# Transformer block with stick-breaking and sparse attention, gated mixing and squared-ReLU feed-forward

A Trainium2 kernel in raw Bass, and a series of changes to it. Each change is traced through the code, then its result is given.

The kernel is written with explicit semaphores: one instruction stream per engine, SBUF tensors placed by byte offset, and regions reused by placing several tensors at one offset. Weight panels stream through a ring of four; the scalar engine rounds each into a high part, another engine subtracts to get the low part, and the tensor engine multiplies the parts into eight PSUM banks. Each bank has a `full` and a `free` semaphore, and `claim`, `filled`, `result` and `emptied` count its uses. In the stick-breaking part, each of the `H` heads clamps, exponentiates and takes logarithms of its logits in `ew[h % 4]`, splits the result into `sp_h[h % 2]` and `sp_l[h % 4]`, and `stick_sums` accumulates suffix sums onto the logits still in the banks. `stick_weights` then writes the exponentials of those banks back into `ew[h % 4]`, with `zc`, `ze`, `zl`, `zs`, `zh`, `zlo` and `c_acc` ordering the steps within and across engines.

## The inputs

The reference program's inputs, by name, type and shape:

~~~text
x: float32 [1, 512, 1024]
norm_attn: float32 [1, 1024]
w_in: float32 [1, 1024, 4888]
rel_bias: float32 [32, 8]
cmp_k_pe: float32 [1, 32, 64]
cmp_k_w1: float32 [1, 2048, 256]
cmp_k_b1: float32 [1, 256]
cmp_k_w2: float32 [1, 256, 64]
cmp_v_pe: float32 [1, 32, 64]
cmp_v_w1: float32 [1, 2048, 256]
cmp_v_b1: float32 [1, 256]
cmp_v_w2: float32 [1, 256, 64]
w_up_nsa: float32 [1, 512, 1024]
w_up_sb: float32 [1, 512, 1024]
w_out: float32 [1, 1024, 1024]
norm_mlp: float32 [1, 1024]
w_ff1: float32 [1, 1024, 4096]
w_ff2: float32 [1, 4096, 1024]
norm_final: float32 [1024]
~~~

## The kernel

This version passes the check below. Parts that the changes do not touch are left out, as marked.

~~~python
import math
from contextlib import ExitStack
import numpy as np
import concourse.bass as bass
from concourse import mybir
F32 = mybir.dt.float32
F32R = mybir.dt.float32r
BF16 = mybir.dt.bfloat16
U32 = mybir.dt.uint32
ALU = mybir.AluOpType
ACT = mybir.ActivationFunctionType
AX = mybir.AxisListType
P = 128
T = 512
D = 1024
KT = D // P
RT = T // P
DH = 64
H = 8
G = 2
HG = H // G
PAIRS = 4
CL, CS = 32, 16
NC = (T - CL) // CS + 1
CM = 256
CI = CL * DH // P
NB = T // 64
TOPK = 4
BUCKETS = 32
FT = 4 * D // P
QF = 4
EPS = 1e-6
ALL = slice(0, P)
GROUP = [slice(0, DH), slice(DH, P)]
HALF = [slice(0, T // 2), slice(T // 2, T)]
BIG = 1e30
FORCE = 1e4
P_CK, P_CV, P_V, P_KS, P_KW, P_QN = 0, 1, 2, 4, 5, 6
P_SV, P_SQK, P_GM = 10, 14, 22
P_UP = P_GM + 16
P_OUT = P_UP + 8
P_FF = P_OUT + 8
FF_ORDER = [(1, 0), (1, 1), (2, 0), (1, 2), (2, 1), (1, 3), (2, 2), (2, 3)]
NPANEL = P_FF + 8 * len(FF_ORDER)
RING = 4
GM_IN_ATT = 12
GM_SB = 4
UNITS = PAIRS * 2 * G * RT
SB_BEFORE = [24, 8] + [12] * 6
SB_BEHIND = [12, 4] + [0] * 6
NS_AHEAD = 8
NS_LAST = 9
NS_PRODUCTS = [0, 0, 24 - NS_AHEAD] + [2, 4, 3, 4, 4, 4, 3, 4] * 7 + [2, 4, 3, 4, 4] + [8, 6, 4, 0, 0]
def gate_steps():
    steps, made = {}, NS_AHEAD
    for i, n in enumerate(NS_PRODUCTS):
        made += n
        while len(steps) < made // 24:
            steps[len(steps)] = i + 1
    return {i: [GM_SB + 1 + j for j in steps if steps[j] == i] for i in steps.values()}
CMP_TRANSPOSE = [0, 2, 5, 7]
def bank_plan():
    order = [(("pan", 0), 0), (("pan", 1), 1), (("v", 0), 2), (("v", 1), 3), ("rms", 6), ("vec0", 7), (("v", 2), 4),
             ("vec1", 6), (("v", 3), 5), ("rcol", 7), (("pan", 4), 0), (("pan", 5), 1), ("dt", 6),
# ... lines 65 to 96 left out
USE = bank_plan()
GATE_STEPS = gate_steps()
# ... lines 99 to 112 left out
def later_use(name, i):
    b, use = USE[name]
    bi, per_i = USE[name[:-1] + (name[-1] + RING,)]
    assert b == bi
    return [b, use + (per_i - use) * i]
def ff_use(stage, n, q, i):
    b, use = USE[("ff", stage, n)]
    bq, per_q = USE[("ff", stage + 2, n)]
    bi, per_i = USE[("ff", stage, n + RING)]
    assert b == bq == bi
    return [b, use + (per_q - use) * q + (per_i - use) * i]
def unit(u):
    run, r = divmod(u, RT)
    p, bg = divmod(run, 2 * G)
    return p, bg // G, bg % G, r, run
def block_kernel(nc, xT, panels, w_gn, norms, rel_bias, pe, w1, b1, w2, onehot, cst, outT):
    with ExitStack() as ctx:
        top = [nc.sbuf_base + (-nc.sbuf_base) % 64]
        fence = ctx.enter_context(nc.sbuf_tensor("arena", [P, (nc.sbuf_usable_end - top[0] - 256) // 4], F32))
        limit = nc.sbuf_usable_end
        def place(name, shape, dt=F32, at=None):
            size = int(np.prod(shape[1:])) * (2 if dt == BF16 else 4)
            size += (-size) % 64
            start = top[0] if at is None else at
            if at is None:
                top[0] += size
            assert start + size <= limit, (name, start + size - limit)
            return nc.alloc_sbuf_tensor_at(name, shape, dt, offset=start)
        def sem(name):
            return ctx.enter_context(nc.semaphore(name))
# ... lines 143 to 216 left out
        c_e = place("c_e", [P, G, NB, TOPK], at=at_gm + 14016)
        c_k = place("c_k", [P, G, NB], at=at_gm + 14272)
        w1s = [place("w1k", [P, CI, CM], at=at_g), place("w1v", [P, CI, CM], at=at_sbk)]
        sqt = place("sqt", [P, 2, T], at=at_sbq)
        sqs = place("sqs", [P, T], at=at_sbq + 4096)
        dts = place("dts", [55, H, P], at=at_sbq + 6144)
        relx = place("relx", [BUCKETS + 1, H], at=at_sbq + 10240)
        pes = place("pes", [P, 2, CI], at=at_sbq + 10304)
        b1s = place("b1s", [P, CM], at=at_sbq + 10496)
        w2k = place("w2k", [P, 2, 2, DH], at=at_sbq + 12544)
        w2v = place("w2v", [P, 2, DH], at=at_sbq + 13568)
        cstb = place("cstb", [P, 2 * P + 2 * T], at=at_sbv)
        gns = place("gns", [P, KT, 3 * H], at=at_sbv + 5632)
        VW = 2 * P + 3 * H
        vw_h = place("vw_h", [P, KT, VW], F32R, at=at_q)
        vw_l = place("vw_l", [P, KT, VW], F32R, at=at_q + 4 * KT * VW)
        kd1 = place("kd1", [P, 2, T], F32R, at=tmp_at)
        sq_odd[1] = place("sq_odd1", [P, T], F32R, at=tmp_at)
        KOFF = [0, T, 2 * T, T + 3 * P]
        KLEN = [T - P * k for k in range(RT)]
        SBW = 2 * T + 2 * P
        behind_gm = at_gm + 2048 * GM_SB
        at_ew = [at_g, at_g + 5120, at_g + 10240, behind_gm + 5120]
        ew = [place(f"ew{i}", [P, SBW], at=at_ew[i]) for i in range(4)]
        sp_h = [place(f"sp_h{i}", [P, SBW], F32R, at=behind_gm + 10240 * (1 - i)) for i in range(2)]
        sp_l = [place(f"sp_l{i}", [P, SBW], F32R, at=at_ew[i]) for i in range(4)]
        ns = [place(f"ns{i}", [P, T], at=at_odd + 2048 * i) for i in range(4)]
        ptp = [place(f"pt{i}", [P, RT + 1, T], at=at_sbk + 10240 * i) for i in range(2)]
        def probs(run, k):
            if run % 2 == 0:
                return ptp[run // 2 % 2][:, k, P * k:T]
            return ptp[run // 2 % 2][:, RT - k, 0:T - P * k]
        def probs_tile(run, r):
            t = ptp[run // 2 % 2]
            if run % 2 == 0:
                return t[:, 0:r + 1, P * r:P * r + P]
            last = t[:, RT, P * r:P * r + P]
            return bass.AP(last.tensor, last.offset, [list(last.ap[0]), [-(T + P), r + 1], [1, P]])
        gm2 = place("gm2", [P, 16 - GM_IN_ATT, T], at=at_g)
        mx = [place(f"mx{i}", [P, T], at=at_sbk + 16384 + 2048 * i) for i in range(4)]
        x_res = place("x_res", [P, KT, T], at=at_sbk)
        h2h = place("h2h", [P, KT, T], F32R, at=at_q)
        h2l = place("h2l", [P, KT, T], F32R, at=at_q + 16384)
        r_h = place("r_h", [P, 2 * 8, T], F32R, at=at_sbv)
        r_l = place("r_l", [P, 2 * 8, T], F32R, at=at_sbv + 32768)
        fin_sq = place("fin_sq", [P, 2, T], at=after_kept)
        fin_ss = place("fin_ss", [P, T], at=after_kept + 4096)
        bank = [ctx.enter_context(nc.psum_tensor(f"bank{i}", [P, T], F32)) for i in range(8)]
        full = [sem(f"bank{i}_full") for i in range(8)]
        free = [sem(f"bank{i}_free") for i in range(8)]
        def where(name):
            return name if isinstance(name, list) else USE[name]
        def claim(eng, name):
            b, n = where(name)
            if not (isinstance(n, int) and n == 0):
                eng.wait_ge(free[b], n)
            return bank[b]
        def filled(ins, name):
            ins.then_inc(full[where(name)[0]], 1)
        def result(eng, name):
            b, n = where(name)
            eng.wait_ge(full[b], n + 1)
            return bank[b]
        def emptied(ins, name):
            ins.then_inc(free[where(name)[0]], 1)
        def stored(eng, name):
            b, n = where(name)
            eng.wait_ge(free[b], n + 1)
        x_in = [sem(f"x_in{i}") for i in range(KT)]
        small_in, table_in, cst_in, gn_in, cmp_in = sem("norms_in"), sem("bias_table_in"), sem("constants_in"), sem("gate_weights_in"), sem("cmp_weights_in")
# ... lines 287 to 305 left out
        r_pos, r_sc, r_hi, r_lo = sem("relu"), sem("relu_squared"), sem("r_hi"), sem("r_lo")
        y_sq, y_ss, rs3, y_fin = sem("y_squared"), sem("y_sqsum"), sem("rstd3_ready"), sem("y_final")
        vf = nc.dram_tensor("bias_by_distance", [H, 2 * T], F32, kind="Internal").ap()
        def gate_tile(i):
            return gm[:, i, :] if i < GM_IN_ATT else gm2[:, i - GM_IN_ATT, :]
        SB_A = [(0, 0, T), (1, T, 2 * T), (2, 2 * T, SBW)]
        def stick_pv_done(eng, h):
            result(eng, ("osb", h // 2))
        def sparse_pv_done(eng, run):
            p, br = divmod(run // 2, 2)
            if br:
                result(eng, ("ons", p))
            else:
                eng.wait_ge(s_pv, p + 1)
        def token_pairs(eng, i):
            stored(eng, ("pan", i))
            for g in range(G):
                src = ckv[64 * g:64 * g + 64, i, :]
                eng.dma_start(x2[i][0:64, g, :], src).then_inc(x2_in[i], 16)
                eng.dma_start(x2[i][64:128, g, 0:T - 1], src[:, 1:T]).then_inc(x2_in[i], 16)
        block = ctx.enter_context(nc.Block())
        @block.sync
        def _(sp):
            def panel(p, i=0):
                if p >= RING:
                    sp.wait_ge(w_used, p - RING + 1 + RING * i)
                sp.dma_start(wraw[p % RING][:], panels[p + RING * i].rearrange("p (k m) -> p k m", k=8)).then_inc(w_in[p % RING], 16)
            def panel_loop(first, last):
                rounds = (last - first) // RING
                with sp.Fori(0, rounds) as i:
                    for j in range(RING):
                        panel(first + j, i)
                for p in range(first + RING * rounds, last):
                    panel(p)
            for k in range(0, KT, 2):
                if k < 4:
                    sp.dma_start(wraw[0][:, 2 * k:2 * k + 4], panels[0].rearrange("p (k m) -> p k m", k=8)[:, 2 * k:2 * k + 4]).then_inc([first_in, w_in[0]][k // 2], 16)
                sp.dma_start(xs[:, k, :], xT[:, k, :]).then_inc(x_in[k], 16)
            panel(1)
            panel(2)
            panel(3)
            sp.dma_start(gns[:], w_gn).then_inc(gn_in, 16)
            sp.dma_start(relx[0:BUCKETS, :], rel_bias).then_inc(table_in, 16)
            sp.dma_start(oneh[:], onehot).then_inc(table_in, 16)
            sp.dma_start(ident[:], cst[:, 2 * P + 2 * T:3 * P + 2 * T]).then_inc(table_in, 16)
            sp.dma_start(pes[:], pe).then_inc(cmp_in, 16)
            sp.dma_start(b1s[:], b1).then_inc(cmp_in, 16)
            sp.dma_start(w2k[:, :, 0, :], w2[0]).then_inc(cmp_in, 16)
            sp.dma_start(w2k[:, :, 1, :], w2[0]).then_inc(cmp_in, 16)
            sp.dma_start(w2v[:], w2[1]).then_inc(cmp_in, 16)
            panel(RING)
            panel(RING + 1)
            for i in range(2):
                sp.dma_start(w1s[i][:], w1[i]).then_inc(cmp_in, 16)
            sp.dma_start(cstb[:], cst[:, 0:2 * P + 2 * T]).then_inc(cst_in, 16)
            sp.dma_start(tables[:], cst[:, 3 * P + 2 * T:]).then_inc(cst_in, 16)
            token_pairs(sp, 1)
            panel_loop(RING + 2, P_GM + GM_SB + 4)
            for q in range(PAIRS):
                stick_pv_done(sp, H - 1 if q >= 2 else H - 3)
                sp.dma_start(hank[:, q], bass.AP(vf.tensor, 3 * P + 2 * T * q, [[1, P], [HG * 2 * T, G], [1, T]])).then_inc(hank_in[q], 16)
            panel_loop(P_GM + GM_SB + 4, P_UP + RING)
            sparse_pv_done(sp, 4 * PAIRS - 1)
            for n in range(RING):
                sp.dma_start(x_res[:, 2 * n:2 * n + 2], xT[:, 2 * n:2 * n + 2, :]).then_inc(xres_in, 16)
                panel(P_UP + RING + n)
            panel_loop(P_UP + 2 * RING, NPANEL)
            for t in range(2):
                for n in range(KT):
                    sp.wait_ge(y_fin, KT * t + n + 1)
                    sp.dma_start(outT[:, n, HALF[t]], x_res[:, n, HALF[t]]).then_inc(out_sem, 16)
            sp.wait_ge(out_sem, 16 * 2 * KT)
        @block.gpsimd
        def _(pool):
            def low(p, i=0):
                s = p % RING
                pool.wait_ge(w_hi, p + 1 + RING * i)
                nc.gpsimd.tensor_tensor(wlo[:, s], wraw[s][:], whi[:, s].bitcast(F32), ALU.subtract).then_inc(w_lo, 1)
            for got, done, half in ((first_hi, first_lo, slice(0, 4)), (w_hi, w_lo, slice(4, 8))):
                pool.wait_ge(got, 1)
                nc.gpsimd.tensor_tensor(wlo[:, 0, half], wraw[0][:, half], whi[:, 0, half].bitcast(F32), ALU.subtract).then_inc(done, 1)
            low(1)
            for c in range(2):
                pool.wait_ge(w_hi, P_V + c + 1)
                nc.gpsimd.tensor_tensor(vw_l[:, :, P * c:P * c + P], wraw[P_V + c][:], vw_h[:, :, P * c:P * c + P].bitcast(F32), ALU.subtract).then_inc(w_lo, 1)
            low(4)
            rounds = (NPANEL - 1) // RING
            with pool.Fori(0, rounds - 1) as i:
                for p in range(RING + 1, 2 * RING + 1):
                    low(p, i)
            for p in range(RING * rounds + 1, NPANEL):
                low(p)
        @block.scalar
        def _(act):
            A = nc.scalar.activation
            def exp_and_ln():
                nc.scalar.preload_act_table_set("natural_log_exp_and_others")
# ... lines 403 to 406 left out
            def split(p):
                s = p % RING
                act.wait_ge(w_in[s], 16 * (p // RING + 1))
                if p >= RING:
                    result(act, panel_product(p - RING))
                A(whi[:, s], wraw[s][:], ACT.Copy).then_inc(w_hi, 1)
            def split_half(p, half):
                s = p % RING
                if half == 0:
                    act.wait_ge(w_in[s], 16 * (p // RING + 1))
                    result(act, panel_product(p - RING))
                ins = A(whi[:, s, 4 * half:4 * half + 4], wraw[s][:, 4 * half:4 * half + 4], ACT.Copy)
                if half == 1:
                    ins.then_inc(w_hi, 1)
            def split_next(stage, n, q, i):
                p = P_FF + 8 * stage + n + RING
                s = p % RING
                act.wait_ge(w_in[s], 16 * (p // RING + 1) + 16 * (4 * q + i))
                result(act, ff_use(stage, n, q, i))
                A(whi[:, s], wraw[s][:], ACT.Copy).then_inc(w_hi, 1)
            for k in range(KT):
                if k < 2:
                    act.wait_ge([first_in, w_in[0]][k], 16)
                    A(whi[:, 0, 4 * k:4 * k + 4], wraw[0][:, 4 * k:4 * k + 4], ACT.Copy).then_inc([first_hi, w_hi][k], 1)
                if k == 0:
                    act.wait_ge(small_in, 16)
                act.wait_ge(x_in[k], 16)
                A(hh[:, k], xs[:, k], ACT.Copy, scale=nrm[:, 0, k:k + 1]).then_inc(h_hi, 1)
            split(1)
            for c in range(2):
                act.wait_ge(w_in[P_V + c], 16)
                A(vw_h[:, :, P * c:P * c + P], wraw[P_V + c][:], ACT.Copy).then_inc(w_hi, 1)
            act.wait_ge(gn_in, 16)
            A(vw_h[:, :, 2 * P:VW], gns[:], ACT.Copy).then_inc(gn_split, 1)
            for k in range(KT):
                if k >= 2:
# ... lines 443 to 455 left out
            act.wait_ge(vec_out, 16)
            act.dma_start(dts[:], bass.AP(vf.tensor, 0, [[16, 55], [2 * T, H], [1, P]])).then_inc(dt_in, 16)
            nt = [0]
            def round_tmp(p, *parts):
                act.wait_ge(t_in, nt[0] + 1)
                b = bank[USE[("pan", p)][0]]
                for a, dst in parts:
                    ins = A(dst, b[a, :], ACT.Copy)
                ins.then_inc(t_hi, 1)
                nt[0] += 1
            def cmp_exp(r):
                act.wait_ge(c_sub, r + 1)
                A(c_p[:, r % 2, :, 0:NC], c_t[:], ACT.Exp, scale=-1.0).then_inc(c_exp, 1)
# ... lines 469 to 482 left out
            act.wait_ge(kc_cp, 1)
            A(kc[:, :, 0], kc32[:], ACT.Copy).then_inc(kc_split, 1)
            split(14)
            split(15)
# ... lines 487 to 490 left out
            def queries_twice(p):
                for o in range(2):
                    A(sq_odd[p % 2][GROUP[o]], sq_h[GROUP[1], p], ACT.Copy).then_inc(q_twice, 1)
                act.wait_ge(q_twice, 3 * p + 2)
                A(sq_h[GROUP[1], p], sq_h[GROUP[0], p], ACT.Copy).then_inc(q_twice, 1)
            for i in range(8):
                p, qk = divmod(i, 2)
                if qk:
                    round_tmp(P_SQK + i, *((GROUP[o], sk[o][GROUP[o], p]) for o in range(2)))
                else:
                    round_tmp(P_SQK + i, (ALL, sq_h[:, p]))
                if i == 3:
                    stored(act, ("pan", P_SQK))
                    queries_twice(0)
                if i in (1, 3):
                    cmp_exp(2 + i // 2)
                split(P_SQK + i + RING)
            def stick_weights(h):
                act.wait_ge(c_acc, h + 1)
                act.wait_ge(zlo, 3 * h + 3)
                for i, lo, hi in SB_A:
                    emptied(A(ew[h % 4][:, lo:hi], bank[3 * (h % 2) + i][:, 0:hi - lo], ACT.Exp), ("z", h, i))
            def stick_out_high(p):
                A(sq_h[:, p], result(act, ("osb", p))[:], ACT.Copy).then_inc(o_hi, 1)
            for h in range(H):
                w = ew[h % 4]
                if h % 2 == 1 and h >= 3:
                    stick_out_high((h - 3) // 2)
                for i, lo, hi in SB_A:
                    act.wait_ge(zc, 3 * h + i + 1)
                    A(w[:, lo:hi], w[:, lo:hi], ACT.Exp).then_inc(ze, 1)
                for i, lo, hi in SB_A:
                    act.wait_ge(ze, 3 * h + i + 1)
                    A(w[:, lo:hi], w[:, lo:hi], ACT.Ln, bias=onec[:], scale=1.0).then_inc(zl, 1)
                if h:
                    stick_weights(h - 1)
                for i, lo, hi in SB_A:
                    act.wait_ge(zs, 3 * h + i + 1)
                    A(sp_h[h % 2][:, lo:hi], w[:, lo:hi], ACT.Copy).then_inc(zh, 1)
                if h % 2 == 0 and h // 2 + 1 < PAIRS:
                    stored(act, ("pan", P_SQK + 7))
                    queries_twice(h // 2 + 1)
                if h == H - 1:
                    for g in range(G):
                        A(kd1[GROUP[g]], kn_h[GROUP[1]], ACT.Copy).then_inc(k_twice, 1)
                    act.wait_ge(k_twice, 2)
                    A(kn_h[GROUP[1]], kn_h[GROUP[0]], ACT.Copy).then_inc(k_twice, 1)
                if h % 2 == 1:
                    split(P_GM + h // 2 + RING)
            stick_weights(H - 1)
            for i in range(UNITS + 5):
                if i == 2:
                    stick_out_high(PAIRS - 1)
                if i < UNITS:
                    n = P * (unit(i)[3] + 1)
                    stored(act, ("s", i))
                    if i >= 4:
                        act.wait_ge(s_rec, i - 3)
                    A(ns[i % 4][:, 0:n], ns[i % 4][:, 0:n], ACT.Exp, scale=-1.0, bias=nmin[:, i % 4:i % 4 + 1],
                      accum_out=rsum[:, i % 4:i % 4 + 1]).then_inc(s_exp, 1)
                if i >= 5 and i % 6 in (5, 1) and i < UNITS:
                    split_half(P_GM + GM_SB + RING + (i - 5) // 6, i % 6 % 5)
                u = i - 3
                if 0 <= u < UNITS:
                    r, run = unit(u)[3:]
                    ps = result(act, ("t", u))
                    if run >= 4 and run % 2 == 0 and r == 0:
                        sparse_pv_done(act, run - 4)
                    emptied(A(probs_tile(run, r),
                              ps[:, 0:P * (r + 1)].rearrange("p (k t) -> p k t", k=r + 1), ACT.Copy), ("t", u))
                if i >= 16 and i % 16 == 4:
                    p = i // 16 - 1
                    A(qn[0][:, p], result(act, ("ons", p))[:], ACT.Copy).then_inc(o_hi, 1)
            for i in range(16):
                j = i // 2 + 8 * (i % 2)
                if i in (2, 6):
                    split(P_UP + 2 + i // 4)
                stored(act, ("gm", j))
                A(gate_tile(j), gate_tile(j), ACT.Sigmoid).then_inc(sig_done, 1)
            exp_and_ln()
            for n in range(KT):
                act.wait_ge(mxs, n + 1)
                A(hh[:, n], mx[2 * (n % 2)][:], ACT.Copy).then_inc(m_hi, 1)
                split(P_UP + n + RING)
            for n in range(KT):
                stored(act, ("out", n))
                A(h2h[:, n], x_res[:, n], ACT.Copy, scale=nrm[:, 1, n:n + 1]).then_inc(h2hi, 1)
                if n >= 2:
                    act.wait_ge(x_ss, n - 1)
                A(tmp[:, n % 2], x_res[:, n], ACT.Square).then_inc(x_sq, 1)
                split(P_OUT + n + RING)
            ps = result(act, "rms2")
            emptied(A(rstd_b[:], ps[:], ACT.Ln, bias=epsc[:], scale=1.0 / D), "rms2")
            stored(act, "rms2")
            A(rstd_b[:], rstd_b[:], ACT.Exp, scale=-1.0).then_inc(rs2, 1)
            def hidden_high(n, nr, row):
                act.wait_ge(r_sc, nr + 1)
                A(r_h[:, row], tmp[:, n % 2], ACT.Copy).then_inc(r_hi, 1)
            for n in range(8):
                split(P_FF + n + RING)
# ... lines 591 to 602 left out
            for n in range(4):
                split(P_FF + 8 * 7 + n + RING)
                stored(act, ("ff", 7, n))
                if n >= 2:
                    act.wait_ge(y_ss, n - 1)
                A(fin_sq[:, n % 2], x_res[:, n], ACT.Square).then_inc(y_sq, 1)
            for t in range(2):
                c = HALF[t]
                for n in range(4):
                    stored(act, ("end", t, n))
                    act.wait_ge(y_ss, 4 * t + n + 3)
                    A(fin_sq[:, n % 2, c], x_res[:, 4 + n, c], ACT.Square).then_inc(y_sq, 1)
                ps = result(act, ("rms3", t))
                if t == 0:
# ... lines 617 to 621 left out
        def _(dve):
            V = nc.vector
# ... lines 624 to 631 left out
            for k in range(KT):
                dve.wait_ge(h_hi, k + 1)
                V.scalar_tensor_tensor(out=hl[:, k], in0=xs[:, k], scalar=nrm[:, 0, k:k + 1], in1=hh[:, k].bitcast(F32),
                                       op0=ALU.mult, op1=ALU.subtract).then_inc(h_lo, 1)
            dve.wait_ge(gn_split, 1)
            V.tensor_tensor(vw_l[:, :, 2 * P:VW], gns[:], vw_h[:, :, 2 * P:VW].bitcast(F32), ALU.subtract).then_inc(gn_split, 1)
            for k in range(KT):
                dve.wait_ge(sq_done, k + 1)
                if k == 0:
                    V.tensor_copy(sqs[:], sqt[:, 0]).then_inc(sqs_done, 1)
                else:
                    dve.wait_ge(sqs_done, k)
                    V.tensor_tensor(sqs[:], sqs[:], sqt[:, k % 2], ALU.add).then_inc(sqs_done, 1)
            def bias_half(i):
                ps = result(dve, f"vec{i}")
                emptied(V.tensor_copy(vec[:, T * i:T * i + T], ps[0:H, :]), f"vec{i}")
# ... lines 648 to 657 left out
            def values(name, i, dst, width):
                ps = result(dve, name)
                for a in range(2):
                    r = 2 * i + a
                    ins = V.tensor_scalar(dst[r], ps[:, width * a:width * a + width], rcol[:, r:r + 1], None, ALU.mult)
                emptied(ins, name)
# ... lines 664 to 670 left out
            for i in range(2):
                dve.wait_ge(x2_in[i], 16 * 4)
                for g in range(G):
# ... lines 674 to 676 left out
                    V.tensor_tensor(bm[i][:, :, 32 * g:32 * g + NC], view,
                                    pes[:, i, :].unsqueeze(2).to_broadcast([P, CI, NC]), ALU.add).then_inc(bm_done, 1)
            dve.wait_ge(gate_st, 1)
            V.tensor_scalar(gate[:], gate[:], 1.0, None, ALU.add).then_inc(gate_st, 1)
            dve.wait_ge(gate_st, 2)
            V.reciprocal(gate[:], gate[:]).then_inc(gate_st, 1)
# ... lines 683 to 685 left out
            def evac(name, scale, *parts):
                i = nt[0]
                nt[0] += 1
                ps = result(dve, name)
                V.scalar_tensor_tensor(out=ps[:], in0=ps[:], scalar=scale, in1=rstd_b[:],
                                       op0=ALU.mult, op1=ALU.mult).then_inc(t_in, 1)
                dve.wait_ge(t_in, i + 1)
                dve.wait_ge(t_hi, i + 1)
                for a, lo, hi in parts:
                    ins = V.tensor_tensor(lo, ps[a, :], hi.bitcast(F32), ALU.subtract)
                emptied(ins, name)
            def evac_queries(j):
                evac(("pan", P_QN + j), -DH ** -0.5, *((GROUP[g], qn[g][GROUP[1 - g], j], qn[g][GROUP[g], j]) for g in range(G)))
# ... lines 699 to 711 left out
            V.tensor_copy(negtri[:], cstb[:, 0:P]).then_inc(cast_done, 1)
            V.tensor_scalar(negones[:], ident[:], 0.0, -1.0, ALU.mult, ALU.add).then_inc(cast_done, 1)
            V.tensor_copy(diag_r[:], cstb[:, P:2 * P]).then_inc(cast_done, 1)
            V.tensor_copy(ident_r[:], ident[:]).then_inc(cast_done, 1)
# ... lines 716 to 722 left out
            dve.wait_ge(kc_split, 1)
            V.tensor_tensor(kc[:, :, 1], kc32[:], kc[:, :, 0].bitcast(F32), ALU.subtract).then_inc(kc_split, 1)
            def cmp_scores(r):
                dview = dmat[:, :, 30 + 8 * r - NC + 1:30 + 8 * r + 1][:, :, ::-1]
                if r:
                    dve.wait_ge(c_exp, r)
                ps = result(dve, ("cs", r))[:].rearrange("p (h a c) -> p h a c", h=H, a=2)
                V.tensor_tensor(c_t[:], ps[:, :, 0, 0:NC], dview, ALU.add).then_inc(c_bias, 1)
                dve.wait_ge(c_bias, r + 1)
                emptied(V.tensor_tensor(c_t[:], ps[:, :, 1, 0:NC], c_t[:], ALU.add), ("cs", r))
                stored(dve, ("cs", r))
                V.tensor_reduce(c_m[:, 0, :], c_t[:], AX.X, ALU.min).then_inc(c_min, 1)
                dve.wait_ge(c_min, r + 1)
                V.tensor_tensor(c_t[:], c_t[:], c_m[:, 0, :].unsqueeze(2).to_broadcast([P, H, NC]), ALU.subtract).then_inc(c_sub, 1)
            sel = [0]
            def step(ins):
                sel[0] += 1
                ins.then_inc(c_link, 1)
                dve.wait_ge(c_link, sel[0])
            def cmp_probs(r):
# ... lines 743 to 767 left out
                step(V.tensor_reduce(c_k[:], c_e[:], AX.X, ALU.max))
                V.tensor_scalar(c_k[:], c_k[:], -BIG, BIG, ALU.mult, ALU.add).then_inc(c_pready, 1)
            def ct_read(r):
                ps = result(dve, ("ct", r))
                ins = V.tensor_copy(pct[:, :, P * r:P * r + P], ps[:, 0:2 * P].rearrange("p (g t) -> p g t", g=G))
                if r >= 2:
                    ins = V.tensor_copy(maskT[0:2 * NB, r - 2, :], ps[0:2 * NB, 2 * P:3 * P])
                emptied(ins, ("ct", r))
# ... lines 776 to 778 left out
            def sb_values(i):
                values(("sv", i), i % 2, [sv[:, r, 2 * P * (i // 2):2 * P * (i // 2) + 2 * P] for r in range(RT)], 2 * P)
# ... lines 781 to 802 left out
            def gate_logit(i):
                if i == GM_SB:
                    dve.wait_ge(c_acc, H)
                emptied(V.tensor_tensor(gate_tile(i), result(dve, ("gm", i))[:], rstd_b[:], ALU.mult), ("gm", i))
            def o_low(name, hi, lo, n):
                ps = result(dve, name)
                dve.wait_ge(o_hi, n + 1)
                emptied(V.tensor_tensor(lo, ps[:], hi.bitcast(F32), ALU.subtract), name)
            for h in range(H):
                w, b = ew[h % 4], 3 * (h % 2)
                if h >= 4:
                    stick_pv_done(dve, h - 4)
                for i, lo, hi in SB_A:
                    result(dve, ("z", h, i))
                    V.tensor_scalar(w[:, lo:hi], bank[b + i][:, 0:hi - lo], 40.0, None, ALU.min).then_inc(zc, 1)
                if h % 2 == 1 and h >= 3:
                    o_low(("osb", (h - 3) // 2), sq_h[:, (h - 3) // 2], sq_l[:, (h - 3) // 2], (h - 3) // 2)
                if h == 0:
                    ct_read(3)
                if h % 2 == 0:
                    gate_logit(h // 2)
                for i, lo, hi in SB_A:
                    dve.wait_ge(zl, 3 * h + i + 1)
                    V.tensor_tensor(w[:, lo:hi], bank[b + i][:, 0:hi - lo], w[:, lo:hi], ALU.max).then_inc(zs, 1)
                for i, lo, hi in SB_A:
                    dve.wait_ge(zh, 3 * h + i + 1)
                    V.tensor_tensor(sp_l[h % 4][:, lo:hi], w[:, lo:hi], sp_h[h % 2][:, lo:hi].bitcast(F32), ALU.subtract).then_inc(zlo, 1)
            gate_logit(GM_SB)
            for i in range(UNITS + 5):
                if i == 2:
                    o_low(("osb", PAIRS - 1), sq_h[:, PAIRS - 1], sq_l[:, PAIRS - 1], PAIRS - 1)
                if i < UNITS:
                    p, br, g, r, run = unit(i)
                    n = P * (r + 1)
                    ps = result(dve, ("s", i))
                    if i % (UNITS // PAIRS) == 0:
                        dve.wait_ge(hank_in[p], 16)
                    if i >= 4:
                        result(dve, ("t", i - 4))
                    emptied(V.tensor_tensor_reduce(ns[i % 4][:, 0:n], ps[:, 0:n], hank[:, p, g, 0:n][:, ::-1], 1.0, 3.0e38,
                                                   ALU.add, ALU.min, nmin[:, i % 4:i % 4 + 1]), ("s", i))
                u = i - 1
                if 0 <= u < UNITS:
                    p, br, g, r, run = unit(u)
                    n = P * (r + 1)
                    dve.wait_ge(s_exp, u + 1)
# ... lines 849 to 858 left out
            for n in range(KT):
# ... lines 860 to 868 left out
                stored(dve, ("up1", n))
                V.tensor_tensor(a[:], a[:], b[:], ALU.add).then_inc(mxs, 1)
                dve.wait_ge(m_hi, n + 1)
                V.tensor_tensor(hl[:, n], a[:], hh[:, n].bitcast(F32), ALU.subtract).then_inc(m_lo, 1)
            dve.wait_ge(xres_in, 16 * RING)
            def add_sq(n, sq, acc, got, done):
                dve.wait_ge(got, n + 1)
                if n == 0:
                    V.tensor_copy(acc, sq).then_inc(done, 1)
                else:
                    dve.wait_ge(done, n)
                    V.tensor_tensor(acc, acc, sq, ALU.add).then_inc(done, 1)
            for n in range(KT):
                ps = result(dve, ("out", n))
# ... lines 883 to 885 left out
                V.scalar_tensor_tensor(out=h2l[:, n], in0=x_res[:, n], scalar=nrm[:, 1, n:n + 1], in1=h2h[:, n].bitcast(F32),
                                       op0=ALU.mult, op1=ALU.subtract).then_inc(h2lo, 1)
                add_sq(n, tmp[:, n % 2], mx[0][:], x_sq, x_ss)
            dve.wait_ge(rs2, 1)
            def hidden_tile(name, n, nr, row, peeled=False):
                t = tmp[:, n % 2]
                ps = result(dve, name)
                if not (peeled and n < 2):
                    dve.wait_ge(r_lo, nr - 1)
                V.tensor_scalar(t, ps[:], 0.0, None, ALU.max).then_inc(r_pos, 1)
                dve.wait_ge(r_pos, nr + 1)
                emptied(V.tensor_tensor(t, ps[:], t, ALU.mult), name)
                stored(dve, name)
                V.tensor_tensor(t, t, rstd_b[:], ALU.mult).then_inc(r_sc, 1)
                dve.wait_ge(r_hi, nr + 1)
                V.tensor_tensor(r_l[:, row], t, r_h[:, row].bitcast(F32), ALU.subtract).then_inc(r_lo, 1)
            def add_product(name, n):
                ps = result(dve, name)
                emptied(V.tensor_tensor(x_res[:, n], ps[:], x_res[:, n], ALU.add), name)
# ... lines 905 to 916 left out
            def final_norm(t):
                c = HALF[t]
                dve.wait_ge(rs3, t + 1)
                for n in range(KT):
                    V.scalar_tensor_tensor(out=x_res[:, n, c], in0=x_res[:, n, c], scalar=nrm[:, 2, n:n + 1], in1=tmp[:, 0, c],
                                           op0=ALU.mult, op1=ALU.mult).then_inc(y_fin, 1)
            for t in range(2):
                c = HALF[t]
# ... lines 925 to 932 left out
        def _(pe_):
            M = nc.tensor.matmul
            def three(out, lh, ll, rh, rl, start, stop, **kw):
                M(out, ll, rh, start=start, stop=False, **kw)
                M(out, lh, rl, start=False, stop=False, **kw)
                return M(out, lh, rh, start=False, stop=stop, **kw)
            def panel(p, name, xh, xl, first=0, last=24, ready=None, more=0, row=0, cols=slice(0, T), tilewise=False):
                s = p % RING
                b = bank[where(name)[0]]
# ... lines 942 to 1014 left out
            def bias_rows(i):
                pe_.wait_ge(table_in, 16 * 3)
                b = claim(pe_, f"vec{i}")
                filled(M(b[0:H, :], relx[:], oneh[:, T * i:T * i + T], start=True, stop=True), f"vec{i}")
# ... lines 1019 to 1067 left out
            def cmp_scores(r):
                pe_.wait_ge(kc_split, 2)
                stored(pe_, ("pan", P_QN + 3))
                b = claim(pe_, ("cs", r))
                for h in range(H):
                    g, j = divmod(h, HG)
                    ins = M(b[:, 64 * h:64 * h + 64], qn[g][:, j, P * r:P * r + P], kc[:, g].rearrange("p a c -> p (a c)"),
                            start=True, stop=True)
                filled(ins, ("cs", r))
            def cmp_transpose(r):
                b = claim(pe_, ("ct", r))
                pe_.wait_ge(c_pready, [1, 2, 4, 6][r])
                for g in range(G):
                    ins = nc.tensor.transpose(b[:, P * g:P * g + P], c_g[:, r % 2, HG * g:HG * g + HG, :].rearrange("p j c -> p (j c)"), ident[:])
                if r >= 2:
                    ins = nc.tensor.transpose(b[0:2 * NB, 2 * P:3 * P], c_k[:].rearrange("p g n -> p (g n)"), ident[:])
                filled(ins, ("ct", r))
# ... lines 1085 to 1088 left out
            for i in range(8):
# ... lines 1090 to 1092 left out
                if i in (1, 3):
                    cmp_scores(2 + i // 2)
            def gate_products(first, count):
                while count:
                    i, m = divmod(first, 24)
                    n = min(count, 24 - m)
                    panel(P_GM + i, ("gm", i), hh, hl, m, m + n)
                    first, count = first + n, count - n
            def logits(h):
                p, odd = divmod(h, 2)
                keys = sk[odd]
                queries = sq_odd[p % 2][:] if odd else sq_h[:, p]
                b = 3 * odd
                for i in range(3):
                    claim(pe_, ("z", h, i))
                stored(pe_, ("pan", P_SQK + 2 * p + 1))
                pe_.wait_ge(q_twice, 3 * p + 3)
                for k in (0, 1, 3, 2):
                    o = bank[b + KOFF[k] // T][:, KOFF[k] % T:KOFF[k] % T + KLEN[k]]
                    kk = slice(P * k, P * k + P)
                    M(o, keys[:, p, kk], queries[:, P * k:T], start=(k != 3), stop=False, skip_group_check=True)
                    M(o, keys[:, p, kk], sq_lo[odd][:, p, P * k:T], start=False, stop=False, skip_group_check=True)
                    ins = M(o[:, 0:P], ident_r[:], diag_r[:], start=False, stop=False, skip_group_check=True)
                    if k != 1:
                        filled(ins, ("z", h, KOFF[k] // T))
            def stick_sums(h):
                b = 3 * (h % 2)
                pe_.wait_ge(zlo, 3 * h + 3)
                for k in range(RT):
                    for j in range(k, RT):
                        c = KOFF[k] % T + P * (j - k)
                        o = bank[b + KOFF[k] // T][:, c:c + KLEN[j]]
                        w = negtri if j == k else negones
                        for part in (sp_l[h % 4], sp_h[h % 2]):
                            ins = M(o, w[:], part[:, KOFF[j]:KOFF[j] + KLEN[j]], start=False, stop=False, skip_group_check=True)
                ins.then_inc(c_acc, 1)
            def stick_pv(p):
                for i in range(3):
                    stored(pe_, ("z", 2 * p, i))
                    stored(pe_, ("z", 2 * p + 1, i))
                o = claim(pe_, ("osb", p))
                for k in range(RT):
                    for half in range(2):
                        h = 2 * p + half
                        ins = M(o[64 * half:64 * half + 64, P * k:T], sv[:, k, DH * h:DH * h + DH],
                                ew[h % 4][:, KOFF[k]:KOFF[k] + KLEN[k]], start=(k == 0), stop=(k == RT - 1), skip_group_check=True)
                filled(ins, ("osb", p))
            pe_.wait_ge(cast_done, 5)
            pe_.wait_ge(zero_done, 5)
            stored(pe_, ("sv", 2))
            stored(pe_, ("sv", 3))
            logits(0)
            gate_done = 0
            for h in range(H):
# ... lines 1147 to 1157 left out
            def scores(u):
                p, br, g, r, run = unit(u)
                n = P * (r + 1)
                b = bank[USE[("s", u)][0]]
                claim(pe_, ("s", u))
                masked = br == 1 and r >= 2
                M(b[:, 0:n], qn[g][:, p, P * r:P * r + P], (kn_h, kd1)[g][:, br, 0:n], start=True, stop=False)
                ins = M(b[:, 0:n], qn[g][:, p, P * r:P * r + P], kn_l[g][:, br, 0:n], start=False, stop=not masked)
                if masked:
                    stored(pe_, ("ct", r))
                    ins = M(b[:, 0:n], maskT[:, r - 2, :], blk_r[:, g, 0:n], start=False, stop=True)
                filled(ins, ("s", u))
# ... lines 1170 to 1175 left out
            def turn(u):
                p, br, g, r, run = unit(u)
                b = bank[USE[("t", u)][0]]
                claim(pe_, ("t", u))
                pe_.wait_ge(s_nrm, u + 1)
                for k in range(r + 1):
                    ins = nc.tensor.transpose(b[:, P * k:P * k + P], ns[u % 4][:, P * k:P * k + P], ident[:])
                filled(ins, ("t", u))
# ... lines 1184 to 1263 left out
            def total(t):
                b = claim(pe_, ("rms3", t))
                pe_.wait_ge(y_ss, 8 + 4 * t)
                filled(M(b[:, HALF[t]], ones[:], fin_ss[:, HALF[t]], start=True, stop=True), ("rms3", t))
# ... lines 1268 to 1273 left out
def bucket(n):
    exact = BUCKETS // 2
    if n < exact:
        return n
    return min(BUCKETS - 1, exact + int(math.log(n / exact) / math.log(128 / exact) * (BUCKETS - exact)))
# ... lines 1279 to 1302 left out
def kernel(**inputs):
# ... lines 1304 to 1309 left out
    def cols(m):
        n = m.shape[1] // P
        return m.reshape(KT, P, n, P).transpose(2, 1, 0, 3).reshape(n, P, KT * P)
    def kvc(i):
        return w_in[:, kv + P * i:kv + P * i + P]
# ... lines 1315 to 1342 left out
    args = [nc.dram_tensor(k, v.shape, mybir.dt.from_np(v.dtype), kind="ExternalInput").ap() for k, v in arrays.items()]
    args.append(nc.dram_tensor("out_0_dram", (P, KT, T), F32, kind="ExternalOutput").ap())
# ... lines 1345 to 1349 left out
~~~

## The check

Each version is built for the chip and then run in the instruction-level simulator with its race detector on. The run must end, and the outputs must be finite and agree with the reference within bounds. A version can fail by a data race (a PSUM bank conflict among them), a semaphore race, a deadlock, NaN or inf, wrong values, a read of memory that it has not written, or a refusal by the build. The simulator fills memory that was never written with NaN and refuses most reads of bytes that still belong to an earlier tile.

## Change 1, to the kernel above

~~~diff
--- before.py
+++ after.py
@@ -238,8 +238,16 @@
         behind_gm = at_gm + 2048 * GM_SB
         at_ew = [at_g, at_g + 5120, at_g + 10240, behind_gm + 5120]
         ew = [place(f"ew{i}", [P, SBW], at=at_ew[i]) for i in range(4)]
-        sp_h = [place(f"sp_h{i}", [P, SBW], F32R, at=behind_gm + 10240 * (1 - i)) for i in range(2)]
-        sp_l = [place(f"sp_l{i}", [P, SBW], F32R, at=at_ew[i]) for i in range(4)]
+        at_sx_h, at_sx_l = top[0], at_gm + 23552
+        top[0] += 1024
+        sx = [place(f"sx{i}", [P, P], at=at_sx_l + 512 * i) for i in range(2)]
+        def with_suffix(name, at, at_sx):
+            n = (at_sx - at) // 4
+            t = place(name, [P, n + P], F32R, at=at)
+            first = t[:, 2 * T:2 * T + P]
+            return t, t[:, n:n + P], bass.AP(first.tensor, first.offset, [list(first.ap[0]), [n - 2 * T, 2], [1, P]])
+        sp_h, sx_h, tail_h = zip(*[with_suffix(f"sp_h{i}", behind_gm + 10240 * (1 - i), at_sx_h + 512 * i) for i in range(2)])
+        sp_l, sx_l, tail_l = zip(*[with_suffix(f"sp_l{i}", at_ew[i], at_sx_l + 512 * (i % 2)) for i in range(4)])
         ns = [place(f"ns{i}", [P, T], at=at_odd + 2048 * i) for i in range(4)]
         ptp = [place(f"pt{i}", [P, RT + 1, T], at=at_sbk + 10240 * i) for i in range(2)]
         def probs(run, k):
@@ -507,7 +515,7 @@
                 split(P_SQK + i + RING)
             def stick_weights(h):
                 act.wait_ge(c_acc, h + 1)
-                act.wait_ge(zlo, 3 * h + 3)
+                act.wait_ge(zlo, 4 * h + 4)
                 for i, lo, hi in SB_A:
                     emptied(A(ew[h % 4][:, lo:hi], bank[3 * (h % 2) + i][:, 0:hi - lo], ACT.Exp), ("z", h, i))
             def stick_out_high(p):
@@ -525,8 +533,10 @@
                 if h:
                     stick_weights(h - 1)
                 for i, lo, hi in SB_A:
-                    act.wait_ge(zs, 3 * h + i + 1)
+                    act.wait_ge(zs, 4 * h + i + 1)
                     A(sp_h[h % 2][:, lo:hi], w[:, lo:hi], ACT.Copy).then_inc(zh, 1)
+                act.wait_ge(zs, 4 * h + 4)
+                A(sx_h[h % 2][:], sx[h % 2][:], ACT.Copy).then_inc(zh, 1)
                 if h % 2 == 0 and h // 2 + 1 < PAIRS:
                     stored(act, ("pan", P_SQK + 7))
                     queries_twice(h // 2 + 1)
@@ -824,9 +834,15 @@
                 for i, lo, hi in SB_A:
                     dve.wait_ge(zl, 3 * h + i + 1)
                     V.tensor_tensor(w[:, lo:hi], bank[b + i][:, 0:hi - lo], w[:, lo:hi], ALU.max).then_inc(zs, 1)
+                dve.wait_ge(zs, 4 * h + 3)
+                V.tensor_tensor(sx[h % 2][:], w[:, 2 * T + P:SBW], w[:, T + 3 * P:2 * T], ALU.add).then_inc(zs, 1)
                 for i, lo, hi in SB_A:
-                    dve.wait_ge(zh, 3 * h + i + 1)
+                    if i == 1:
+                        dve.wait_ge(zs, 4 * h + 4)
+                    dve.wait_ge(zh, 4 * h + i + 1)
                     V.tensor_tensor(sp_l[h % 4][:, lo:hi], w[:, lo:hi], sp_h[h % 2][:, lo:hi].bitcast(F32), ALU.subtract).then_inc(zlo, 1)
+                dve.wait_ge(zh, 4 * h + 4)
+                V.tensor_tensor(sx_l[h % 4], sx[h % 2][:], sx_h[h % 2].bitcast(F32), ALU.subtract).then_inc(zlo, 1)
             gate_logit(GM_SB)
             for i in range(UNITS + 5):
                 if i == 2:
@@ -1117,14 +1133,19 @@
                         filled(ins, ("z", h, KOFF[k] // T))
             def stick_sums(h):
                 b = 3 * (h % 2)
-                pe_.wait_ge(zlo, 3 * h + 3)
+                pe_.wait_ge(zlo, 4 * h + 4)
                 for k in range(RT):
-                    for j in range(k, RT):
+                    for j in range(k, 2 if k < 2 else RT):
                         c = KOFF[k] % T + P * (j - k)
                         o = bank[b + KOFF[k] // T][:, c:c + KLEN[j]]
                         w = negtri if j == k else negones
                         for part in (sp_l[h % 4], sp_h[h % 2]):
                             ins = M(o, w[:], part[:, KOFF[j]:KOFF[j] + KLEN[j]], start=False, stop=False, skip_group_check=True)
+                    if k < 2:
+                        c = KOFF[k] % T + P * (2 - k)
+                        o = bank[b + KOFF[k] // T][:, c:c + 2 * P]
+                        for part in (tail_l[h % 4], tail_h[h % 2]):
+                            M(o, negones[:], part, start=False, stop=False, skip_group_check=True)
                 ins.then_inc(c_acc, 1)
             def stick_pv(p):
                 for i in range(3):
~~~

A suffix tile `sx`, split into `sx_h` and `sx_l`, lets `stick_sums` replace the `j` = 2 and 3 products for `k < 2` with one two-block product. Two things are to be checked: whether every wait on `zs`, `zh` and `zlo` matches four increments per head, and whether `tail_h` and `tail_l` address exactly the intended blocks, with `sx` overwritten only after its readers finish.

Per head, `zs` rises at three `ALU.max` results and the `ALU.add` into `sx`, `zh` at three `sp_h` copies and one `sx_h` copy, `zlo` at three `sp_l` subtractions and one into `sx_l`. Head `h` owns values 4h+1 to 4h+4 of each, and every wait names one of these. The sum reads columns 896:1024 and 1152:1280 of `w`; `sp_l` overwrites 0:512 first and the rest behind `dve.wait_ge(zs, 4 * h + 4)`.

Each tail addresses 1024:1152 and `n:n + P`, and `at` plus 4n bytes is `at_sx`. These hold block 2 for query tile 2 and blocks 2 plus 3 for tile 3, added at 256:512 for `k` 0 and 128:384 for `k` 1. The in-place `sx_l` write follows the scalar engine's read through `zh`.

Head h+2 refills `sx` behind its `zl` waits, whose logarithms come after `stick_weights(h)` and its `c_acc` wait. Matmuls complete in program order (the Trainium skill, "TensorE: Matmul & The Clock Gate"), so `stick_sums(h)` has finished reading.

Verdict: it passes the check.

Result: the version passed the check.

## Change 2, on top of change 1

This one passes the check and is taken as given; a later change starts from it.

~~~diff
--- before.py
+++ after.py
@@ -536,7 +536,7 @@
                     act.wait_ge(zs, 4 * h + i + 1)
                     A(sp_h[h % 2][:, lo:hi], w[:, lo:hi], ACT.Copy).then_inc(zh, 1)
                 act.wait_ge(zs, 4 * h + 4)
-                A(sx_h[h % 2][:], sx[h % 2][:], ACT.Copy).then_inc(zh, 1)
+                A(sx_h[h % 2], sx[h % 2][:], ACT.Copy).then_inc(zh, 1)
                 if h % 2 == 0 and h // 2 + 1 < PAIRS:
                     stored(act, ("pan", P_SQK + 7))
                     queries_twice(h // 2 + 1)
~~~

## Change 3, on top of change 2

~~~diff
--- before.py
+++ after.py
@@ -515,7 +515,7 @@
                 split(P_SQK + i + RING)
             def stick_weights(h):
                 act.wait_ge(c_acc, h + 1)
-                act.wait_ge(zlo, 4 * h + 4)
+                act.wait_ge(zlo, 3 * h + 3)
                 for i, lo, hi in SB_A:
                     emptied(A(ew[h % 4][:, lo:hi], bank[3 * (h % 2) + i][:, 0:hi - lo], ACT.Exp), ("z", h, i))
             def stick_out_high(p):
~~~

The wait on `zlo` in `stick_weights` goes from `4 * h + 4` to `3 * h + 3`, while the vector engine still increments `zlo` four times per head. Two things are to be checked: whether the wait on `c_acc` orders the exponentials into `ew[h % 4]` after all writes of `sp_l[h % 4]`, and whether `stick_sums` itself waits for every `zlo` increment of head `h`.

`stick_weights(h)` begins with `act.wait_ge(c_acc, h + 1)`, and its exponentials read the banks that `stick_sums(h)` accumulates on the strength of that wait alone. They write `ew[h % 4]`, which lies at `at_ew[h % 4]` on the bytes of `sp_l[h % 4]`. The weaker `zlo` wait orders little by itself: for `h` = 7 it asks for 24, a value reached when head 5 ends. The order comes through `c_acc`, whose increment sits on the last matmul of `stick_sums(h)`. The Trainium skill ("TensorE: Matmul & The Clock Gate") states that matmuls complete in program order, so all reads of `sp_l[h % 4]` are over by then.

`stick_sums(h)` opens with `pe_.wait_ge(zlo, 4 * h + 4)`, and the vector engine makes four increments per head, three for `sp_l` and one for `sx_l`. For `h` = 7 that is 32, the full total of eight heads. Every `zlo` write of head `h` therefore precedes its matmuls, and they precede `c_acc` at h+1. When the scalar engine passes `c_acc`, `zlo` already exceeds 3h+3. The later refill of `sx_h` and `sp_h` in head h+2 stands behind the same chain.

Verdict: it passes the check.

Result: the version passed the check.

## Change 4, on top of change 1

~~~diff
--- before.py
+++ after.py
@@ -238,16 +238,19 @@
         behind_gm = at_gm + 2048 * GM_SB
         at_ew = [at_g, at_g + 5120, at_g + 10240, behind_gm + 5120]
         ew = [place(f"ew{i}", [P, SBW], at=at_ew[i]) for i in range(4)]
+        sp_h = [place(f"sp_h{i}", [P, SBW], F32R, at=behind_gm + 10240 * (1 - i)) for i in range(2)]
+        sp_l = [place(f"sp_l{i}", [P, SBW], F32R, at=at_ew[i]) for i in range(4)]
         at_sx_h, at_sx_l = top[0], at_gm + 23552
         top[0] += 1024
+        sx_h = [place(f"sx_h{i}", [P, P], F32R, at=at_sx_h + 512 * i) for i in range(2)]
         sx = [place(f"sx{i}", [P, P], at=at_sx_l + 512 * i) for i in range(2)]
-        def with_suffix(name, at, at_sx):
+        sx_l = [place(f"sx_l{i}", [P, P], F32R, at=at_sx_l + 512 * i) for i in range(2)]
+        def suffix_view(name, at, at_sx):
             n = (at_sx - at) // 4
-            t = place(name, [P, n + P], F32R, at=at)
-            first = t[:, 2 * T:2 * T + P]
-            return t, t[:, n:n + P], bass.AP(first.tensor, first.offset, [list(first.ap[0]), [n - 2 * T, 2], [1, P]])
-        sp_h, sx_h, tail_h = zip(*[with_suffix(f"sp_h{i}", behind_gm + 10240 * (1 - i), at_sx_h + 512 * i) for i in range(2)])
-        sp_l, sx_l, tail_l = zip(*[with_suffix(f"sp_l{i}", at_ew[i], at_sx_l + 512 * (i % 2)) for i in range(4)])
+            t = place(name, [P, n + P], F32R, at=at)[:, 2 * T:2 * T + P]
+            return bass.AP(t.tensor, t.offset, [list(t.ap[0]), [n - 2 * T, 2], [1, P]])
+        tail_h = [suffix_view(f"tail_h{i}", behind_gm + 10240 * (1 - i), at_sx_h + 512 * i) for i in range(2)]
+        tail_l = [suffix_view(f"tail_l{i}", at_ew[i], at_sx_l + 512 * (i % 2)) for i in range(4)]
         ns = [place(f"ns{i}", [P, T], at=at_odd + 2048 * i) for i in range(4)]
         ptp = [place(f"pt{i}", [P, RT + 1, T], at=at_sbk + 10240 * i) for i in range(2)]
         def probs(run, k):
@@ -842,7 +845,7 @@
                     dve.wait_ge(zh, 4 * h + i + 1)
                     V.tensor_tensor(sp_l[h % 4][:, lo:hi], w[:, lo:hi], sp_h[h % 2][:, lo:hi].bitcast(F32), ALU.subtract).then_inc(zlo, 1)
                 dve.wait_ge(zh, 4 * h + 4)
-                V.tensor_tensor(sx_l[h % 4], sx[h % 2][:], sx_h[h % 2].bitcast(F32), ALU.subtract).then_inc(zlo, 1)
+                V.tensor_tensor(sx_l[h % 2][:], sx[h % 2][:], sx_h[h % 2][:].bitcast(F32), ALU.subtract).then_inc(zlo, 1)
             gate_logit(GM_SB)
             for i in range(UNITS + 5):
                 if i == 2:
~~~

The change places `sp_h`, `sp_l`, `sx_h` and `sx_l` as separate tensors and keeps spanning tensors only for the views `tail_h` and `tail_l`. Two things are to be checked: whether the build and simulator accept products that read through `tail_h` and `tail_l` bytes written through other tensors, and whether `sx_l[h % 2]` names the bytes that `tail_l[h % 4]` reads.

In `stick_sums(0)` with `k` = 0, the products for `j` = 0 and 1 read through `sp_l[0]` and `sp_h[0]`, the names through which those bytes were written. The next product takes `tail_l[0]`, an access pattern on a tensor of its own that `suffix_view` places at `at_ew[0]`. Its first block, columns 1024:1152, was written by the vector engine as `sp_l[0][:, 1024:1280]`; its second was written as `sx_l[0]`. No instruction writes through `tail_l0`, so the bytes still belong to `sp_l0` when the matmul reads them under another name. The check refuses such a read.

`sx_l[h % 2]` starts at `at_sx_l + 512 * (h % 2)`, and the second block of `tail_l[h % 4]` starts at `at_sx_l + 512 * (i % 2)` with `i` = `h % 4`. The parities agree, so the bytes are the intended ones, and a chip, which sees addresses only, would read the right data.

`tail_h[0]` has the same fault against `sp_h[0]` and `sx_h[0]`, but it stands second in the pair, so `tail_l[0]` is refused first.

Verdict: it reads memory that it has not written, or goes out of bounds.

Result: the version read memory that it had not written, or went out of bounds.

~~~text
RuntimeError: Attempt to read data for sbuf tensor tail_l0_152 (id: 110) accessed memory that's potentially conflicting with
  - sp_l0_140 (line 140, 
~~~

## Change 5, to the kernel above

~~~diff
--- before.py
+++ after.py
@@ -507,7 +507,7 @@
                 split(P_SQK + i + RING)
             def stick_weights(h):
                 act.wait_ge(c_acc, h + 1)
-                act.wait_ge(zlo, 3 * h + 3)
+                act.wait_ge(zlo, 4 * h + 4)
                 for i, lo, hi in SB_A:
                     emptied(A(ew[h % 4][:, lo:hi], bank[3 * (h % 2) + i][:, 0:hi - lo], ACT.Exp), ("z", h, i))
             def stick_out_high(p):
~~~

The wait on `zlo` in `stick_weights` goes from `3 * h + 3` to `4 * h + 4`, and nothing else is altered. Two things are to be checked: whether the vector engine can bring `zlo` to `4 * h + 4` without work that follows `stick_weights(h)` on the scalar engine, and whether the increments over all `H` heads reach the value that `stick_weights(H - 1)` awaits.

The vector engine raises `zlo` at the subtraction into `sp_l[h % 4]`, once for each of the three entries of `SB_A`, so head 0 leaves it at 3. The scalar engine calls `stick_weights(0)` in its iteration for `h` = 1, after that head's `ACT.Ln` passes and before its copies into `sp_h[1]`. `stick_sums(0)` needs only `zlo` 3, so `c_acc` reaches 1 and the scalar engine stops at `zlo` 4.

The fourth increment belongs to head 1's first subtraction, which stands behind `dve.wait_ge(zh, 3 * h + i + 1)`, here 4. `zh` is 3 after head 0, and its fourth increment is head 1's first `sp_h` copy, behind `stick_weights(0)`. The Trainium skill ("PSUM — Partial Sum Buffer") calls the ScalarE queue strict FIFO, so the copy cannot pass. The scalar engine waits for `zlo` 4, the vector engine for `zh` 4, and each holds the increment that the other needs.

The total is a second fault: eight heads give 24, while `stick_weights(7)` asks for 32. Execution never gets there, because the circle closes in head 1.

Verdict: it deadlocks.

Result: the version deadlocked.

~~~text
DeadlockException: Deadlock detected!
simulate(): machine quiescent with 24 timeline(s) still parked — deadlock:
  core 0 I-2011: parked on SemWait { wait: SyncWait { sync_type: semaphore, id: 177, ant_name: Some("softplus_hi"), wait_mode: sem_ge_imm, wait_value: Some(4), wait_reg: None }, receive_overhead_ns: 7 }
  core 0 I-2013: parked on DeviceAcquire { device: Engine { engine: DVE, component: WAIT_STAGE }, role: OTHER, parts: DeviceParts { mask: 65535, mode: 0 } }
  core 0 I-2015: parked on DeviceAcquire { device: Engine { engine: DVE, component: WAIT_STAGE }, role: OTHER, parts: DeviceParts { mask: 65535, mode: 0 } }
  core 0 I-2017: parked on DeviceAcquire { device: Engine { engine: DVE, component: WAIT_STAGE }, role: OTHER, parts: DeviceParts { mask: 65535, mode: 0 } }
[cut]
~~~
